# A change to a kernel

A Trainium2 kernel in raw Bass. Each change is traced through the code before it is run; then its result is given, and at the end why.

## The inputs

From the reference program:

~~~python
D_MODEL = 1024
BATCH = 1
SEQ = 256
DEPTH = 2
D_MIX = D_MODEL
DIFF_HEADS = 4
DIFF_QK_DIM = D_MIX // 16
DIFF_V_DIM = 2 * DIFF_QK_DIM
RET_HEADS = 4
RET_K_DIM = D_MIX // 16
RET_V_DIM = D_MIX // 8
D_FF = ((8 * D_MODEL // 3 + 255) // 256) * 256
Q_BLOCK = 128
RET_CHUNK = 128
NORM_EPS = 1e-6
HALF_STEP = 0.5
LAMBDA_INIT_STD = 0.1
DIFF_QK_W = DIFF_HEADS * 2 * DIFF_QK_DIM
DIFF_V_W = DIFF_HEADS * DIFF_V_DIM
RET_QK_W = RET_HEADS * RET_K_DIM
RET_V_W = RET_HEADS * RET_V_DIM
IN_COLS = 2 * DIFF_QK_W + DIFF_V_W + 2 * RET_QK_W + 2 * RET_V_W
OUT_ROWS = DIFF_V_W + RET_V_W
kernel_name = 'hymba_diffattn_retention_macaron'
_drawn_inputs = setup_inputs
def setup_inputs(seed: int = 0) -> dict:
    key = jax.random.key(seed)
    ks = jax.random.split(key, 20)
    f32 = jnp.float32
    def normal(k, shape, scale):
        return jax.random.normal(k, shape, f32) * scale
    def gain(k, shape):
        return 1.0 + 0.02 * jax.random.normal(k, shape, f32)
    return {
        'x': normal(ks[0], (BATCH, SEQ, D_MODEL), 1.0),
        'norm_ffn1': gain(ks[1], (DEPTH, D_MODEL)),
        'w1_gate': normal(ks[2], (DEPTH, D_MODEL, D_FF), D_MODEL ** -0.5),
        'w1_up': normal(ks[3], (DEPTH, D_MODEL, D_FF), D_MODEL ** -0.5),
        'w1_down': normal(ks[4], (DEPTH, D_FF, D_MODEL), D_FF ** -0.5),
        'norm_mix': gain(ks[5], (DEPTH, D_MODEL)),
        'w_in': normal(ks[6], (DEPTH, D_MODEL, IN_COLS), D_MODEL ** -0.5),
        'lambda_q1': normal(ks[7], (DEPTH, DIFF_QK_DIM), LAMBDA_INIT_STD),
        'lambda_k1': normal(ks[8], (DEPTH, DIFF_QK_DIM), LAMBDA_INIT_STD),
        'lambda_q2': normal(ks[9], (DEPTH, DIFF_QK_DIM), LAMBDA_INIT_STD),
        'lambda_k2': normal(ks[10], (DEPTH, DIFF_QK_DIM), LAMBDA_INIT_STD),
        'diff_subln': gain(ks[11], (DEPTH, DIFF_V_DIM)),
        'w_out': normal(ks[12], (DEPTH, OUT_ROWS, D_MODEL), OUT_ROWS ** -0.5),
        'norm_ffn2': gain(ks[13], (DEPTH, D_MODEL)),
        'w2_gate': normal(ks[14], (DEPTH, D_MODEL, D_FF), D_MODEL ** -0.5),
        'w2_up': normal(ks[15], (DEPTH, D_MODEL, D_FF), D_MODEL ** -0.5),
        'w2_down': normal(ks[16], (DEPTH, D_FF, D_MODEL), D_FF ** -0.5),
        'norm_final': gain(ks[17], (D_MODEL,)),
    }
def setup_inputs(seed=0):
    import zlib
    import numpy as np
    out = dict(_drawn_inputs(seed))
    spreads = {}
    factors = {'norm_ffn1': 3.58,
     'lambda_q2': 4.459,
     'diff_subln': 13.26,
     'norm_ffn2': 5.569,
     'norm_final': 8.251}
    for name, (base, spread) in spreads.items():
        noise = np.random.default_rng([zlib.crc32(name.encode()), seed]).standard_normal(out[name].shape)
        drawn = base * np.exp(spread * noise) if base else spread * noise
        out[name] = __import__('jax').numpy.asarray(drawn.astype(out[name].dtype))
    for name, factor in factors.items():
        out[name] = (out[name] * factor).astype(out[name].dtype)
    return out
~~~

## The kernel

This version passes the check below. Parts that the changes do not touch are left out, as marked.

~~~python
from contextlib import ExitStack
import numpy as np
import concourse.bass as bass
from concourse import mybir
F32 = mybir.dt.float32
F32R = mybir.dt.float32r
BF16 = mybir.dt.bfloat16
U16 = mybir.dt.uint16
ALU = mybir.AluOpType
ACT = mybir.ActivationFunctionType
P = 128
D, SEQ, DEPTH = 1024, 256, 2
TT = SEQ // P
KT = D // P
# ... lines 15 to 17 left out
HEADS = 4
QK = D // 16
V = 2 * QK
EPS = 1e-6
MASKED = -3.0e38
SCALE = QK ** -0.5
PIECE = 2048
RAW, SLOTS = 3, 6
AHEAD = 2
FFN_PIECES = 3 * STEPS
# ... lines 28 to 34 stand in the diff
assert LP % SLOTS == 0 and STEPS % 2 == 1
LOOPED = (STEPS - 5) // 2
W0 = 2 * (PROJ - 1) + 4
SLOPES = [2.0 ** (-8.0 * (h + 1) / HEADS) for h in range(HEADS)]
LOG_DECAY = [float(np.log(1.0 - 2.0 ** (-5.0 - h))) for h in range(HEADS)]
LOG_SCALE = float(np.log(SCALE))
FAR = 3.0e38
LAM_INIT = [0.8 - 0.6 * float(np.exp(-0.3 * l)) for l in range(DEPTH)]
def build(nc, x_in, norm_ffn1, w1_gate, w1_up, w1_down, norm_mix, w_in, lam_q1, lam_k1, lam_q2, lam_k2,
          subln, w_out, norm_ffn2, w2_gate, w2_up, w2_down, norm_final, out):
    ctx = ExitStack()
    with ctx:
        def sb(name, shape, dt=F32):
            return ctx.enter_context(nc.sbuf_tensor(name, shape, dt))
        def sem(name):
            return ctx.enter_context(nc.semaphore(name))
        raw = sb("raw", [P, RAW, PIECE])
        w_hi = sb("w_hi", [P, SLOTS, PIECE], F32R)
        w_lo = sb("w_lo", [P, SLOTS, PIECE], F32R)
        x = sb("x", [P, TT, D])
        wide = sb("wide", [P, TT, D])
        xT_hi = sb("xT_hi", [P, KT, SEQ], F32R)
        xT_lo = sb("xT_lo", [P, KT, SEQ], F32R)
        aT_hi = sb("aT_hi", [P, 4, SEQ], F32R)
        aT_lo = sb("aT_lo", [P, 4, SEQ], F32R)
        gT = sb("gT", [P, 3 * DEPTH * KT])
        hid = sb("hid", [P, 1024])
        silu_g = hid[:, 0:512].rearrange("p (t n) -> p t n", t=TT)
        hidden = hid[:, 512:1024].rearrange("p (t n) -> p t n", t=TT)
        dv = sb("dv", [P, TT, 512])
        rqk = sb("rqk", [P, TT, 512])
        rv = sb("rv", [P, TT, 512])
        gate = sb("gate", [P, TT, 512])
        qT = sb("qT", [P, HEADS, SEQ])
        kT = sb("kT", [P, HEADS, SEQ])
        rT = sb("rT", [P, 4, SEQ])
        bias8 = sb("bias8", [P, HEADS, SEQ])
        decay = sb("decay", [P, HEADS, SEQ])
        ident = sb("ident", [P, P])
        probs_back = sb("probs_back", [P, 768])
# ... lines 75 to 84 left out
        gsub = sb("gsub", [P, V])
# ... lines 86 to 96 left out
        junk = rT[:, :, :].rearrange("p a n -> p (a n)")
        dq_dk = wide
        gain_rows = rv[0:3 * DEPTH * KT, 0, 0:P]
        gain = gate[:, :, :].rearrange("p t n -> p (t n)")
        def z(h, c, a, b):
            o = ((h % 2) * 2 + c) * 384
            return wide[:, :, :].rearrange("p t n -> p (t n)")[:, o + a:o + b]
        def probsT(h, a, b):
# ... lines 105 to 120 stand in the diff
        tp = [ctx.enter_context(nc.psum_tensor(f"tp{i}", [P, 512], F32)) for i in range(2)]
        raw_loaded = [sem(f"raw_loaded{i}") for i in range(RAW)]
        x_loaded = [sem(f"x_loaded{i}") for i in range(TT)]
        x_half_loaded = [sem(f"x_half_loaded{i}") for i in range(TT)]
        gains_loaded, gT_psum, gT_done = sem("gains_loaded"), sem("gT_psum"), sem("gT_done")
        half_loaded = [sem(f"half_loaded{i}") for i in range(AHEAD)]
        hi_half, lo_half = sem("hi_half"), sem("lo_half")
        lam_sums = sem("lam_sums")
        lam_loaded, gain_loaded, out_stored = (sem(n) for n in ("lam_loaded", "gain_loaded", "out_stored"))
        consts_made, pool_steps, decay_exp, lam_steps, lam_exped = (sem(n) for n in ("consts_made", "pool_steps", "decay_exp", "lam_steps", "lam_exped"))
        hi_done = sem("hi_done")
        lo_done = sem("lo_done")
        slot_free = sem("slot_free")
        acc_ready, x_new, xg_done, sq_done, rstd_done, xT_psum, xT_hi_done, xT_lo_done = (
            sem(n) for n in ("acc_ready", "x_new", "xg_done", "sq_done", "rstd_done", "xT_psum", "xT_hi_done", "xT_lo_done"))
        rstd_tmp, normed, x_first_hi, half_sq_done, eps_added = sem("rstd_tmp"), sem("normed"), sem("x_first_hi"), sem("half_sq_done"), sem("eps_added")
        gu_ready, silu_done, hidden_done, aT_read = (sem(n) for n in ("gu_ready", "silu_done", "hidden_done", "aT_read"))
        blocks_done, rows_out, rows_in, dT_hi_done, dT_lo_done = (sem(n) for n in ("blocks_done", "rows_out", "rows_in", "dT_hi_done", "dT_lo_done"))
        last_blocks_done, hT_hi_done, hT_lo_done = (sem(n) for n in ("last_blocks_done", "hT_hi_done", "hT_lo_done"))
        last_out, last_in = [sem(f"last_out{i}") for i in range(TT)], [sem(f"last_in{i}") for i in range(TT)]
# ... lines 141 to 147 stand in the diff
        probsT_done, pv_ready, o_sq_done, o_rstd_done, o_done = (
            sem(n) for n in ("probsT_done", "pv_ready", "o_sq_done", "o_rstd_done", "o_done"))
        ret_ready, retT_done, ro_ready, ro_sq_done, ro_rstd_done, ro_done = (
            sem(n) for n in ("ret_ready", "retT_done", "ro_ready", "ro_sq_done", "ro_rstd_done", "ro_done"))
        head_tmp = sem("head_tmp")
        end_sq_done, end_steps, end_summed, end_rstd_done, end_scaled = (sem(n) for n in ("end_sq_done", "end_steps", "end_summed", "end_rstd_done", "end_scaled"))
        mT_psum, mT_hi_done, mT_lo_done = sem("mT_psum"), sem("mT_hi_done"), sem("mT_lo_done")
        layer_vals, scores_seen = sem("layer_vals"), sem("scores_seen")
# ... lines 156 to 158 left out
        def _(sp):
            sp.sem_inc(lo_done, RAW)
            def load_x(tt, half):
                cols = slice(half * 512, (half + 1) * 512)
                sp.dma_start(x[:, tt, cols], x_in[0, tt * P:(tt + 1) * P, cols]).then_inc((x_half_loaded, x_loaded)[half][tt], 16)
            load_x(0, 0)
            def load(layer, it, pos, srcs, n=PIECE):
                sp.wait_ge(lo_done, LP * layer + SLOTS * it + pos + 1)
                dst = raw[:, pos % RAW, 0:n]
                for half, src in enumerate(srcs):
# ... lines 169 to 174 left out
                    sp.dma_start(d, src).then_inc(raw_loaded[pos % RAW], 16)
            def ffn(layer, base, wg, wu, wd):
# ... lines 177 to 181 left out
                def load_first():
                    for pos in range(AHEAD):
                        sp.wait_ge(lo_done, LP * layer + pos + 1)
                        for part, loaded in enumerate((half_loaded, raw_loaded)):
                            dst = raw[:, pos, part * 1024:(part + 1) * 1024].rearrange("p (k g n) -> p k g n", k=2, g=2)
                            for g, w in enumerate((wg, wu)):
                                rows = slice(pos * 512 + part * 256, pos * 512 + (part + 1) * 256)
                                sp.dma_start(dst[:, :, g, :], w[layer, rows, 0:CH].rearrange("(k p) n -> p k n", p=P)).then_inc(loaded[pos], 16)
# ... lines 190 to 232 left out
        def _(pool):
            def entry(q, tt):
                pool.wait_ge(sq_done, TT * q + tt + 1)
                nc.gpsimd.tensor_scalar(tmp[:, tt:tt + 1], ssq[:, tt:tt + 1], 1.0 / D, EPS, ALU.mult, ALU.add).then_inc(rstd_tmp, 1)
# ... lines 237 to 280 left out
            pairs = lams.rearrange("p (m b) (l n) -> p m b l n", b=2, l=DEPTH)
            dots = pairs[:, :, 0, :, :]
            nc.gpsimd.tensor_tensor(dots, dots, pairs[:, :, 1, :, :], ALU.mult).then_inc(lam_sums, 1)
            for i in range(6):
                n = QK >> (i + 1)
                dst = dots[:, :, :, 0:n] if n > 1 else lam_dot.rearrange("p (l m n) -> p m l n", m=2, n=1)
# ... lines 287 to 316 left out
        def _(act):
# ... lines 318 to 358 left out
            def ffn(layer, f, base):
# ... lines 360 to 370 left out
                def send(m, par):
                    act.wait_ge(blocks_done, 2 * m + 2)
                    act.dma_start(bounce[par, :, :, :], blocks[par][:, :, :, :, :].rearrange("p q t k n -> p q (t k n)")).then_inc(rows_out, 16)
                def fetch(m, par, guard=True):
                    act.wait_ge(rows_out, 16 * m + 16)
                    if guard:
                        act.wait_ge(dT_lo_done, 2 * m)
                    for q in range(4):
                        act.dma_start(hidT[32 * q:32 * q + 32, :, :, :, :].rearrange("c b t k n -> c b (t k n)"),
                                      bounce[par, :, q, :].rearrange("(b c) n -> c b n", b=4)).then_inc(rows_in, 16)
                def turned_hi(m, par, tt):
                    act.wait_ge(rows_in, 64 * m + 64)
                    nc.scalar.activation(aT_hi[:, 2 * par:2 * par + 2, tt * P:(tt + 1) * P].rearrange("p k (b n) -> p k b n", b=4),
                                         hidT[:, :, tt, :, :].rearrange("p b k n -> p k b n"), ACT.Copy).then_inc(dT_hi_done, 1)
# ... lines 385 to 394 left out
                def last_hi(tt):
                    act.wait_ge(last_in[tt], 64 * i + 64)
                    nc.scalar.activation(aT_hi[:, 0:2, tt * P:(tt + 1) * P].rearrange("p k (b n) -> p k b n", b=4),
                                         last_hidT[:, :, tt, :, :].rearrange("p b k n -> p k b n"), ACT.Copy).then_inc(hT_hi_done, 1)
# ... lines 399 to 443 left out
            def head_squares(n, src, done):
                dst, half = h_ssq[:, 4 * n:4 * n + 4], n % 2
                for i in range(4):
                    ins = nc.scalar.activation(junk[:, (4 * half + i) * P:(4 * half + i + 1) * P], src[:, i * P:(i + 1) * P], ACT.Square, accum_out=dst[:, i:i + 1])
                ins.then_inc(done, 1)
            def mixer(layer):
                def read_proj(c, tt, dst, func=ACT.Copy):
                    if tt == 0:
                        act.wait_ge(proj_ready, PROJ * layer + c + 1)
                    else:
                        act.wait_ge(slot_free, SLOTS + LP * layer + MIX0 + (2 * c + 2 if c < PROJ - 1 else W0))
                    nc.scalar.activation(dst, gu[tt][:, :], func, scale=rstd[:, tt:tt + 1]).then_inc(proj_read, 1)
                def exps(h):
                    act.wait_ge(negmax_done, HEADS * layer + h + 1)
                    for t, (a, b) in enumerate(((0, 256), (256, 384))):
                        for c in range(2):
                            i = (h % 2) * 4 + 2 * t + c
                            ins = nc.scalar.activation(z(h, c, a, b), z(h, c, a, b), ACT.Exp, bias=nmx[:, i:i + 1],
                                                       accum_out=sums[:, i:i + 1])
                    ins.then_inc(exp_done, 1)
                def send_probs(pair):
                    act.wait_ge(probs_blocked, 4 * layer + 2 * pair + 2)
                    act.dma_start(probs_bounce[pair, :, :, :].rearrange("p q n -> p (q n)"),
                                  probs_blocks(pair).rearrange("p q h i n -> p (q h i n)")).then_inc(p_out, 16)
                def fetch_probs(pair):
                    act.wait_ge(p_out, 16 * (2 * layer + pair + 1))
                    act.wait_ge(probsT_done, HEADS * layer + 2 * pair)
                    for q in range(4):
                        act.dma_start(probs_back[32 * q:32 * q + 32, :].rearrange("c (b n) -> c b n", b=4),
                                      probs_bounce[pair, :, q, :].rearrange("(b c) n -> c b n", b=4)).then_inc(p_in, 16)
                def read_probsT(h):
# ... lines 475 to 483 stand in the diff
                    act.wait_ge(turned_blocks, 6 * layer + n + 1)
                    act.dma_start(turn_bounce[n, :, :, :].rearrange("p q n -> p (q n)"),
                                  turn_blocks(n).rearrange("p q i n -> p (q i n)")).then_inc(done, 16)
                def fetch(n, back, done):
                    for q in range(4):
                        act.dma_start(back[32 * q:32 * q + 32, :].rearrange("c (b n) -> c b n", n=P),
                                      turn_bounce[n:n + 2, :, q, :].rearrange("t (b c) n -> c (t b) n", b=4)).then_inc(done, 16)
# ... lines 491 to 563 stand in the diff
                              norm.rearrange("l (k p) -> (l k) p", p=P)).then_inc(gains_loaded, 16)
            act.wait_ge(pool_steps, 5)
            for h in range(HEADS):
                nc.scalar.activation(decay[:, h, :], decay[:, h, :], ACT.Exp, bias=log_scale, scale=LOG_DECAY[h]).then_inc(decay_exp, 1)
            def first_x_hi(tt, half, bank):
                act.wait_ge(gT_done, 1)
                act.wait_ge(xT_psum, tt + 2 * half + 1)
                for k in range(4):
                    kt = 4 * half + k
                    ins = nc.scalar.activation(xT_hi[:, kt, tt * P:(tt + 1) * P], bank[:, k * P:(k + 1) * P], ACT.Copy, scale=gT[:, kt:kt + 1])
# ... lines 574 to 581 left out
            first_x_hi(1, 0, acc[0])
# ... lines 583 to 612 left out
            nc.scalar.activation(x[:, 1, 512:1024], wide[:, 1, 512:1024], ACT.Copy, scale=end_rstd[:, 1:2]).then_inc(end_scaled, 1)
# ... lines 614 to 616 left out
        def _(dve):
# ... lines 618 to 641 left out
            def lo_of(dst, src, hi, done):
                nc.vector.tensor_tensor(dst, src, hi.bitcast(F32), ALU.subtract).then_inc(done, 1)
            def residual(q, tt, factor, used):
                for half in range(2):
# ... lines 646 to 650 left out
                    nc.vector.scalar_tensor_tensor(x[:, tt, cols], acc[2 * tt + half][:, :], factor, x[:, tt, cols],
                                                   ALU.mult, ALU.add).then_inc(x_new, 1)
# ... lines 653 to 667 left out
            def ffn(layer, f, base):
# ... lines 669 to 677 left out
                def to_blocks(e, m, par, tt, guard=True):
                    dve.wait_ge(hidden_done, e + tt + 1)
                    if guard:
                        dve.wait_ge(rows_out, 16 * m - 16)
                    nc.vector.transpose(blocks[par][:, :, tt, :, :].rearrange("p q k n -> p k q n"),
                                        hidden[:, tt, :].rearrange("p (k q n) -> p k q n", k=2, q=4)).then_inc(blocks_done, 1)
# ... lines 684 to 739 left out
            def mixer(layer):
                def prep(pos, n=PIECE):
                    split_lo(layer, MIX0 + pos, 0, n)
                def to_blocks(n, read, src):
                    dve.wait_ge(proj_read, 2 * PROJ * layer + read)
                    nc.vector.transpose(turn_blocks(n).rearrange("p q i n -> p i q n"),
                                        src.rearrange("p (i q n) -> p i q n", i=4, q=4)).then_inc(turned_blocks, 1)
                def turned(n, landed, dst, done):
                    dve.wait_ge(landed, 64 * layer + 64)
                    nc.vector.tensor_copy(dst.rearrange("p i (b n) -> p i b n", b=4),
                                          turn_back(n).rearrange("p b i n -> p i b n")).then_inc(done, 1)
                def probs_to_blocks(h):
                    dve.wait_ge(probs_done, 2 * (HEADS * layer + h) + 2)
                    nc.vector.transpose(probs_blocks(h // 2)[:, :, h % 2, :, :].rearrange("p q i n -> p i q n"),
                                        z(h, 0, 0, 384).rearrange("p (i q n) -> p i q n", i=3, q=4)).then_inc(probs_blocked, 1)
                def biased_max(h):
                    dve.wait_ge(scores_ready, HEADS * layer + h + 1)
                    dve.sem_inc(scores_seen, 1)
                    dve.wait_ge(consts_made, 2)
                    for t, (a, b) in enumerate(((0, 256), (256, 384))):
                        for c in range(2):
                            i = (h % 2) * 4 + 2 * t + c
                            nc.vector.tensor_tensor_reduce(
                                out=z(h, c, a, b), in0=acc[2 * (h % 2) + c][:, a:b], in1=bias8[:, h, SEQ - (b - a):SEQ],
                                scale=SCALE, scalar=MASKED, op0=ALU.add, op1=ALU.max,
                                accum_out=mx[:, i:i + 1]).then_inc(max_done, 1)
                    hs = slice((h % 2) * 4, (h % 2) * 4 + 4)
                    dve.wait_ge(max_done, 4 * (HEADS * layer + h + 1))
                    nc.vector.tensor_scalar(nmx[:, hs], mx[:, hs], -1.0, None, ALU.mult).then_inc(negmax_done, 1)
                def probs(h):
# ... lines 770 to 775 left out
                    nc.vector.tensor_scalar(odd, odd, neg_lam, None, ALU.mult).then_inc(rec_steps, 1)
                    for t, (a, b) in enumerate(((0, 256), (256, 384))):
                        i = (h % 2) * 4 + 2 * t
                        nc.vector.tensor_scalar(z(h, 0, a, b), z(h, 0, a, b), rec[:, i:i + 1], None, ALU.mult).then_inc(probs_part, 1)
                    dve.wait_ge(rec_steps, 2 * g + 2)
                    for t, (a, b) in enumerate(((0, 256), (256, 384))):
                        i = (h % 2) * 4 + 2 * t + 1
                        dve.wait_ge(probs_part, 2 * g + t + 1)
                        nc.vector.scalar_tensor_tensor(z(h, 0, a, b), z(h, 1, a, b), rec[:, i:i + 1], z(h, 0, a, b),
                                                       ALU.mult, ALU.add).then_inc(probs_done, 1)
                def diff_norm(pair, src):
                    dve.wait_ge(o_rstd_done, 2 * layer + pair + 1)
                    for t in range(TT):
                        for hh in range(2):
                            i = 2 * t + hh
                            ins = nc.vector.scalar_tensor_tensor(
# ... lines 792 to 851 stand in the diff
                                                             gate[:, tt, vs], ALU.mult, ALU.mult)
                    ins.then_inc(ro_done, 1)
                prep(14)
# ... lines 855 to 866 stand in the diff
            dve.wait_ge(gT_done, 1)
            dve.wait_ge(xT_psum, 1)
            nc.vector.tensor_tensor(xT_hi[:, 0:4, 0:P], tp[0][:, :].rearrange("p (k n) -> p k n", k=4),
                                    gT[:, 0:4].unsqueeze(2).broadcast_to([P, 4, P]), ALU.mult).then_inc(x_first_hi, 1)
            def first_x_lo(tt, half, bank, when, count):
                dve.wait_ge(when, count)
                for k in range(4):
                    kt, ts = 4 * half + k, slice(tt * P, (tt + 1) * P)
                    ins = nc.vector.scalar_tensor_tensor(xT_lo[:, kt, ts], bank[:, k * P:(k + 1) * P], gT[:, kt:kt + 1],
                                                         xT_hi[:, kt, ts].bitcast(F32), ALU.mult, ALU.subtract)
                ins.then_inc(xT_lo_done, 1)
            first_x_lo(0, 0, tp[0], x_first_hi, 1)
            split_first_lo(0, 0, [0])
            first_x_lo(1, 0, acc[0], xT_hi_done, 2)
            split_first_lo(0, 0, [1])
            first_x_lo(0, 1, tp[1], xT_hi_done, 3)
            split_first_lo(0, 1, [0])
            first_x_lo(1, 1, acc[1], xT_hi_done, 4)
# ... lines 885 to 901 left out
            for tt in range(TT):
                residual(q, tt, 0.5, LP * DEPTH)
                for half in range(2):
                    cols = slice(half * 512, (half + 1) * 512)
                    dve.wait_ge(x_new, 4 * q + 2 * tt + half + 1)
                    nc.vector.tensor_tensor(wide[:, tt, cols], x[:, tt, cols], gain[:, cols], ALU.mult).then_inc(xg_done, 1)
                dve.wait_ge(end_rstd_done, tt + 1)
                dve.wait_ge(xg_done, 4 * q + 2 * tt + 2)
                for half in range(2 - tt):
                    cols = slice(half * 512, (half + 1) * 512)
                    nc.vector.tensor_scalar(x[:, tt, cols], wide[:, tt, cols], end_rstd[:, tt:tt + 1], None, ALU.mult).then_inc(normed, 1)
        @block.tensor
        def _(pe):
# ... lines 915 to 993 left out
            def add_rows(layer, it, tt, pos, src_hi, src_lo, k0, first=False, last=False, hook=None):
                if tt == 0:
                    piece_ready(layer, pos, it)
                slot = pos % SLOTS
                for half in range(2):
                    if hook and half:
                        hook()
                    for k in range(2):
                        cs, ts = slice(k * D + half * 512, k * D + (half + 1) * 512), slice(tt * P, (tt + 1) * P)
                        ins = three(acc[2 * tt + half][:, :], src_hi[:, k0 + k, ts], src_lo[:, k0 + k, ts],
                                    w_hi[:, slot, cs], w_lo[:, slot, cs], first and k == 0, last and k == 1)
                    if (tt, half) == (1, 1):
                        ins.then_inc(slot_free, 1)
                    elif last:
                        ins.then_inc(acc_ready, 1)
                return ins
# ... lines 1010 to 1076 left out
            def mixer(layer):
                q = 3 * layer + 1
                n_read = 2 * PROJ * layer
                def block_of(c, tt, hook=None):
                    if c:
                        pe.wait_ge(proj_read, n_read + 2 * c - 1 + tt)
                    project(layer, 0, tt, MIX0 + 2 * c, 2 if c < PROJ - 1 else 4, proj_ready, hook, None if c else q)
                def transposes(dst, srcs, done):
                    for i, src in enumerate(srcs):
                        ins = nc.tensor.transpose(dst[:, i * P:(i + 1) * P], src, ident[:, :])
                    ins.then_inc(done, 1)
                def four(src):
                    return [src[:, i * P:(i + 1) * P] for i in range(4)]
                def scores(h):
                    for a, b, qt in ((0, SEQ, 1), (SEQ, 384, 0)):
                        for c in range(2):
                            rows = slice(c * QK, (c + 1) * QK)
                            ins = nc.tensor.matmul(acc[2 * (h % 2) + c][:, a:b], qT[rows, h, qt * P:(qt + 1) * P],
                                                   kT[rows, h, 0:b - a], start=True, stop=True)
                    ins.then_inc(scores_ready, 1)
                def causal(dst, done):
                    for cols, pairs in dst:
                        for i, (blk, vt) in enumerate(pairs):
                            ins = nc.tensor.matmul(cols, blk, vt, start=i == 0, stop=i == len(pairs) - 1)
                    ins.then_inc(done, 1)
                def diff_out(pair, bank):
                    todo = []
                    for t in range(TT):
                        for hh in range(2):
                            h = 2 * pair + hh
                            vs = slice(h * V, (h + 1) * V)
                            pairs = [(probsT(h, 256, 384), dv[:, 0, vs])] if t == 0 else \
                                [(probsT(h, 0, 128), dv[:, 0, vs]), (probsT(h, 128, 256), dv[:, 1, vs])]
                            todo.append((bank[:, (2 * t + hh) * V:(2 * t + hh + 1) * V], pairs))
                    causal(todo, pv_ready)
                block_of(0, 0, lambda: enter_T(q, 1))
                block_of(0, 1)
                for c in (1, 2):
# ... lines 1115 to 1170 stand in the diff
            pe.sem_inc(slot_free, SLOTS)
            def warm(n):
                for _ in range(n):
                    nc.tensor.transpose(gu[1][:, 0:P], ident[:, :], ident[:, :])
            pe.wait_ge(consts_made, 1)
            warm(16)
            pe.wait_ge(gains_loaded, 16 * 3)
            n = 3 * DEPTH * KT
            nc.tensor.transpose(gu[0][:, 0:n], gain_rows, ident[0:n, 0:n]).then_inc(gT_psum, 1)
# ... lines 1180 to 1185 left out
            first_x_T(0, 0, tp[0])
# ... lines 1187 to 1193 left out
def kernel(**inputs):
# ... lines 1195 to 1200 left out
    for name in _INS:
        a = _np.ascontiguousarray(inputs[name])
        arrays[f"in_{name}_dram"] = a
        args.append(nc.dram_tensor(f"in_{name}_dram", a.shape, _mybir.dt.from_np(a.dtype), kind="ExternalInput").ap())
# ... lines 1205 to 1208 left out
~~~

## The check

Each version is built for the chip and then run in the instruction-level simulator with its race detector on. The run must end, and the outputs must be finite and agree with the reference within bounds. A version can fail by a data race, a semaphore race, a deadlock, NaN or inf, wrong values, a read of memory that it has not written, or a refusal by the build. The simulator fills memory that was never written with NaN and refuses most reads of bytes that still belong to an earlier tile. The race detector takes semaphore waits and drains, with what follows from them, as order. Queue order serves between TensorE's matmuls and transposes, except in the row-tile case below; on another engine it does not order a compute instruction's write after an earlier compute instruction's read, whatever the distance. It also counts as data races, when nothing orders them, two engines on one PSUM bank and 32-partition quadrant, reads included; two matmuls from different row tiles of one tiling mode into one bank and quadrant; and two Pool instructions in which different Q7 cores both read or both write the same 16 partitions, the cores being counted from each operand's start partition. A wait on an engine's compute instruction covers its earlier compute instructions. Most reads of SBUF or PSUM bytes last written under another tensor's name are refused, padding included.

## Change 1, to the kernel above

~~~diff
--- before.py
+++ after.py
@@ -28,7 +28,7 @@
 PROJ = 6
 MIX_PIECES = 2 * (PROJ - 1) + 4 + 4
 MIX0 = FFN_PIECES
-BLOCK_COLS = (0, 1, 3, 4, 5, 2)
+BLOCK_COLS = (3, 0, 1, 5, 4, 2)
 OUT_ROWS = (2, 3, 0, 1)
 FFN2 = MIX0 + MIX_PIECES
 LP = FFN2 + FFN_PIECES
@@ -105,16 +105,16 @@
             t = (qT, kT)[h % 2]
             return t[:, 2 * (h // 2):2 * (h // 2) + 2, :].rearrange("p a n -> p (a n)")[:, a:b]
         def turn_blocks(n):
-            t = (rv[:, 0, :], rv[:, 1, :], dv[:, 0, :], dv[:, 1, :], wide[:, 1, 0:512], wide[:, 1, 512:1024])[n]
+            t = (rv, dv, wide)[n // 2][:, n % 2, 0:512]
             return t.rearrange("p (q i n) -> p q i n", q=4, i=4)
         def turn_back(n):
-            t = gate[:, n, :] if n < 2 else hid[:, n % 2 * 512:(n % 2 + 1) * 512]
+            t = dv[:, n % 2, :] if n >= 4 else hid[:, n % 2 * 512:(n % 2 + 1) * 512]
             return t.rearrange("p (b i n) -> p b i n", b=4, i=4)
         def probs_blocks(pair):
-            t = (rqk, dv)[pair]
+            t = (dv, rqk)[pair]
             return t[:, :, :].rearrange("p t n -> p (t n)")[:, 0:768].rearrange("p (q h i n) -> p q h i n", q=4, h=2, i=3)
         def retT(h, a, b):
-            t = hid[:, :] if h < 2 else rqk[:, :, :].rearrange("p t n -> p (t n)")
+            t = (hid, probs_back)[h // 2]
             return t[:, (h % 2) * 384 + a:(h % 2) * 384 + b]
         acc = [ctx.enter_context(nc.psum_tensor(f"acc{i}", [P, 512], F32)) for i in range(4)]
         gu = [ctx.enter_context(nc.psum_tensor(f"gu{i}", [P, 512], F32)) for i in range(2)]
@@ -141,7 +141,7 @@
         proj_ready, proj_read = sem("proj_ready"), sem("proj_read")
         turned_blocks, probs_blocked = sem("turned_blocks"), sem("probs_blocked")
         q_out, k_out, q_in, k_in, r_in, p_out, p_in = (sem(n) for n in ("q_out", "k_out", "q_in", "k_in", "r_in", "p_out", "p_in"))
-        r_out = [sem(f"r_out{i}") for i in range(TT)]
+        r_out = sem("r_out")
         q_turned, k_turned, r_turned = (sem(n) for n in ("q_turned", "k_turned", "r_turned"))
         scores_ready, max_done, negmax_done, exp_done, rec_steps, probs_part, probs_done = (
             sem(n) for n in ("scores_ready", "max_done", "negmax_done", "exp_done", "rec_steps", "probs_part", "probs_done"))
@@ -475,9 +475,9 @@
                     act.wait_ge(p_in, 64 * (2 * layer + h // 2 + 1))
                     nc.scalar.activation(probsT(h, 0, 384).rearrange("p (i b n) -> p i b n", i=3, b=4),
                                          probs_back[:, :].rearrange("p (b h i n) -> p h i b n", b=4, h=2, i=3)[:, h % 2, :, :, :], ACT.Copy).then_inc(probsT_done, 1)
-                def mixed_hi(n, dst, src):
+                def mixed_hi(n, dst, src, k=4):
                     act.wait_ge(mT_psum, 4 * layer + n + 1)
-                    nc.scalar.activation(dst, src[:, :].rearrange("p (k n) -> p k n", k=4), ACT.Copy).then_inc(mT_hi_done, 1)
+                    nc.scalar.activation(dst, src[:, :].rearrange("p (k n) -> p k n", k=k), ACT.Copy).then_inc(mT_hi_done, 1)
                 def prep(pos, n=PIECE):
                     split_hi(layer, MIX0 + pos, 0, n)
                 def send(n, done):
@@ -491,73 +491,72 @@
                 act.wait_ge(rstd_done, TT * (3 * layer + 1) + TT)
                 prep(2)
                 prep(3)
-                read_proj(0, 0, dq_dk[:, 0, 0:512])
+                read_proj(0, 0, rqk[:, 0, :])
+                send(0, r_out)
+                read_proj(0, 1, rqk[:, 1, :])
+                send(1, r_out)
                 prep(4)
-                send(0, q_out)
-                read_proj(0, 1, dq_dk[:, 1, 0:512])
                 prep(5)
-                send(1, q_out)
-                read_proj(1, 0, dq_dk[:, 0, 512:1024])
+                read_proj(1, 0, dq_dk[:, 0, 0:512])
+                act.wait_ge(r_out, 32 * (layer + 1))
+                fetch(0, hid, r_in)
                 prep(6)
-                send(2, k_out)
-                read_proj(1, 1, dq_dk[:, 1, 512:1024])
+                send(2, q_out)
+                read_proj(1, 1, dq_dk[:, 1, 0:512])
+                prep(7)
+                send(3, q_out)
+                read_proj(2, 0, dq_dk[:, 0, 512:1024])
+                send(4, k_out)
+                prep(8)
+                read_proj(2, 1, dq_dk[:, 1, 512:1024])
+                send(5, k_out)
                 act.wait_ge(q_out, 32 * (layer + 1))
-                fetch(0, gate[:, :, :].rearrange("p t n -> p (t n)"), q_in)
-                prep(7)
-                send(3, k_out)
-                read_proj(2, 0, rqk[:, 0, :])
-                prep(8)
-                send(4, r_out[0])
+                act.wait_ge(r_turned, 2 * (layer + 1))
+                fetch(2, hid, q_in)
+                prep(9)
+                read_proj(3, 0, gate[:, 0, :], ACT.Silu)
                 act.wait_ge(k_out, 32 * (layer + 1))
-                fetch(2, hid, k_in)
-                read_proj(2, 1, rqk[:, 1, :])
-                prep(9)
-                send(5, r_out[1])
-                read_proj(3, 0, rv[:, 0, :])
+                fetch(4, dv[:, :, :].rearrange("p t n -> p (t n)"), k_in)
+                prep(10, PIECE // 2)
+                prep(11, PIECE // 2)
+                read_proj(3, 1, gate[:, 1, :], ACT.Silu)
+                prep(12, PIECE // 2)
+                prep(13, PIECE // 2)
                 act.wait_ge(lam_sums, 7)
                 own = bass.ds(2 * layer, 2)
                 nc.scalar.activation(lam_exp[:, own], lam_dot[:, own], ACT.Exp).then_inc(lam_exped, 1)
-                prep(10, PIECE // 2)
-                for tt in range(TT):
-                    act.wait_ge(r_out[tt], 16 * (layer + 1))
-                act.wait_ge(k_turned, 2 * (layer + 1))
-                fetch(4, hid, r_in)
+                read_proj(4, 0, rv[:, 0, :])
                 exps(0)
                 exps(1)
-                read_proj(3, 1, rv[:, 1, :])
-                prep(11, PIECE // 2)
+                prep(14)
+                read_proj(4, 1, rv[:, 1, :])
                 send_probs(0)
-                prep(12, PIECE // 2)
                 exps(2)
                 exps(3)
-                fetch_probs(0)
-                read_proj(4, 0, gate[:, 0, :], ACT.Silu)
-                read_proj(4, 1, gate[:, 1, :], ACT.Silu)
-                prep(13, PIECE // 2)
-                read_probsT(0)
-                read_probsT(1)
                 for tt in range(TT):
                     act.wait_ge(ro_ready, 2 * layer + tt + 1)
                     head_squares(2 + tt, tp[tt], ro_sq_done)
                 send_probs(1)
-                prep(14)
+                fetch_probs(0)
+                read_proj(5, 0, dv[:, 0, :])
+                for tt in range(TT):
+                    mixed_hi(tt, aT_hi[:, :, tt * P:(tt + 1) * P], tp[tt])
+                read_probsT(0)
+                read_probsT(1)
                 fetch_probs(1)
-                read_proj(5, 0, dv[:, 0, :])
+                read_proj(5, 1, dv[:, 1, :])
                 prep(15)
-                for tt in range(TT):
-                    mixed_hi(tt, aT_hi[:, :, tt * P:(tt + 1) * P], tp[tt])
                 read_probsT(2)
                 read_probsT(3)
-                read_proj(5, 1, dv[:, 1, :])
-                for tt in range(TT):
-                    act.wait_ge(ro_rstd_done, 2 * layer + tt + 1)
-                    act.wait_ge(pv_ready, 2 * layer + tt + 1)
-                    head_squares(tt, gu[tt], o_sq_done)
+                act.wait_ge(pv_ready, 2 * layer + 1)
+                head_squares(0, gu[0], o_sq_done)
                 prep(16)
+                act.wait_ge(pv_ready, 2 * layer + 2)
+                head_squares(1, gu[1], o_sq_done)
                 prep(17)
-                mixed_hi(2, xT_hi[:, 4:8, 0:P], tp[0])
+                mixed_hi(2, xT_hi[:, 4:6, :], tp[0], 2)
                 ahead(layer, FFN2, [0])
-                mixed_hi(3, xT_hi[:, 4:8, P:SEQ], tp[1])
+                mixed_hi(3, xT_hi[:, 6:8, :], tp[1], 2)
                 ahead(layer, FFN2, [1])
             for i, norm in enumerate((norm_ffn1, norm_mix, norm_ffn2)):
                 act.dma_start(gain_rows[i * DEPTH * KT:(i + 1) * DEPTH * KT, :],
@@ -792,60 +791,54 @@
                                 dv[:, t, (2 * pair + hh) * V:(2 * pair + hh + 1) * V], src[:, i * V:(i + 1) * V],
                                 h_rstd[:, 4 * pair + i:4 * pair + i + 1], gsub[:, :], ALU.mult, ALU.mult)
                     ins.then_inc(o_done, 1)
-                def mixed_lo(n, dst, hi, src):
+                def mixed_lo(n, dst, hi, src, k=4):
                     dve.wait_ge(mT_hi_done, 4 * layer + n + 1)
-                    lo_of(dst, src[:, :].rearrange("p (k n) -> p k n", k=4), hi, mT_lo_done)
+                    lo_of(dst, src[:, :].rearrange("p (k n) -> p k n", k=k), hi, mT_lo_done)
                 prep(2)
                 prep(3)
-                to_blocks(0, 1, dq_dk[:, 0, 0:512])
+                to_blocks(0, 1, rqk[:, 0, :])
+                to_blocks(1, 2, rqk[:, 1, :])
                 prep(4)
-                to_blocks(1, 2, dq_dk[:, 1, 0:512])
                 prep(5)
-                to_blocks(2, 3, dq_dk[:, 0, 512:1024])
+                to_blocks(2, 3, dq_dk[:, 0, 0:512])
                 prep(6)
-                to_blocks(3, 4, dq_dk[:, 1, 512:1024])
+                to_blocks(3, 4, dq_dk[:, 1, 0:512])
                 prep(7)
-                to_blocks(4, 5, rqk[:, 0, :])
-                for tt in range(TT):
-                    turned(tt, q_in, qT[:, :, tt * P:(tt + 1) * P], q_turned)
+                to_blocks(4, 5, dq_dk[:, 0, 512:1024])
+                for tt in range(TT):
+                    turned(tt, r_in, rT[:, :, tt * P:(tt + 1) * P], r_turned)
                 prep(8)
-                to_blocks(5, 6, rqk[:, 1, :])
-                for tt in range(TT):
-                    turned(2 + tt, k_in, kT[:, :, tt * P:(tt + 1) * P], k_turned)
+                to_blocks(5, 6, dq_dk[:, 1, 512:1024])
                 prep(9)
-                biased_max(0)
-                dve.wait_ge(r_out[0], 16 * (layer + 1))
-                biased_max(1)
+                for tt in range(TT):
+                    turned(2 + tt, q_in, qT[:, :, tt * P:(tt + 1) * P], q_turned)
+                dve.wait_ge(q_turned, 2 * layer + 2)
+                dve.wait_ge(decay_exp, HEADS)
+                for h in range(HEADS):
+                    dve.wait_ge(ret_ready, HEADS * layer + h + 1)
+                    nc.vector.tensor_tensor(retT(h, 0, SEQ), acc[h][:, 0:SEQ], decay[:, h, :], ALU.mult)
+                    nc.vector.tensor_tensor(retT(h, SEQ, 384), acc[h][:, SEQ:384], decay[:, h, 0:P], ALU.mult).then_inc(retT_done, 1)
+                prep(10, PIECE // 2)
+                prep(11, PIECE // 2)
+                for tt in range(TT):
+                    turned(4 + tt, k_in, kT[:, :, tt * P:(tt + 1) * P], k_turned)
+                prep(12, PIECE // 2)
+                prep(13, PIECE // 2)
                 dve.wait_ge(lam_exped, layer + 1)
                 nc.vector.tensor_tensor(neg_lam, lam_exp[:, bass.ds(2 * layer + 1, 1)], lam_exp[:, bass.ds(2 * layer, 1)],
                                         ALU.subtract).then_inc(layer_vals, 1)
                 dve.wait_ge(layer_vals, 3 * layer + 2)
                 nc.vector.tensor_tensor(neg_lam, neg_lam, neg_init[:, bass.ds(layer, 1)], ALU.add).then_inc(layer_vals, 1)
                 dve.wait_ge(layer_vals, 3 * layer + 3)
-                prep(10, PIECE // 2)
-                for h in (0, 1):
-                    probs(h)
-                    probs_to_blocks(h)
-                for h in (2, 3):
-                    biased_max(h)
-                for tt in range(TT):
-                    turned(4 + tt, r_in, rT[:, :, tt * P:(tt + 1) * P], r_turned)
-                prep(11, PIECE // 2)
-                dve.wait_ge(decay_exp, HEADS)
-                dve.wait_ge(p_out, 16 * (2 * layer + 1))
-                for h in range(HEADS):
-                    dve.wait_ge(ret_ready, HEADS * layer + h + 1)
-                    nc.vector.tensor_tensor(retT(h, 0, SEQ), acc[h][:, 0:SEQ], decay[:, h, :], ALU.mult)
-                    nc.vector.tensor_tensor(retT(h, SEQ, 384), acc[h][:, SEQ:384], decay[:, h, 0:P], ALU.mult).then_inc(retT_done, 1)
-                prep(12, PIECE // 2)
-                for h in (2, 3):
-                    probs(h)
-                    probs_to_blocks(h)
-                prep(13, PIECE // 2)
-                dve.wait_ge(ro_ready, 2 * layer + 2)
+                for pair in range(2):
+                    for h in (2 * pair, 2 * pair + 1):
+                        biased_max(h)
+                    for h in (2 * pair, 2 * pair + 1):
+                        probs(h)
+                        probs_to_blocks(h)
                 for tt in range(TT):
                     dve.wait_ge(ro_rstd_done, 2 * layer + tt + 1)
-                    dve.wait_ge(proj_read, 2 * PROJ * layer + 9 + tt)
+                    dve.wait_ge(proj_read, 2 * PROJ * layer + 7 + tt)
                     for h in range(HEADS):
                         vs = slice(h * V, (h + 1) * V)
                         ins = nc.vector.scalar_tensor_tensor(rv[:, tt, vs], tp[tt][:, vs], h_rstd[:, 8 + 4 * tt + h:9 + 4 * tt + h],
@@ -855,12 +848,12 @@
                 for tt in range(TT):
                     mixed_lo(tt, aT_lo[:, :, tt * P:(tt + 1) * P], aT_hi[:, :, tt * P:(tt + 1) * P], tp[tt])
                 prep(15)
+                diff_norm(0, gu[0])
                 prep(16)
-                for pair in range(2):
-                    diff_norm(pair, gu[pair])
-                mixed_lo(2, xT_lo[:, 4:8, 0:P], xT_hi[:, 4:8, 0:P], tp[0])
+                diff_norm(1, gu[1])
+                mixed_lo(2, xT_lo[:, 4:6, :], xT_hi[:, 4:6, :], tp[0], 2)
                 prep(17)
-                mixed_lo(3, xT_lo[:, 4:8, P:SEQ], xT_hi[:, 4:8, P:SEQ], tp[1])
+                mixed_lo(3, xT_lo[:, 6:8, :], xT_hi[:, 6:8, :], tp[1], 2)
                 ahead(layer, FFN2)
             dve.wait_ge(gT_psum, 1)
             nc.vector.tensor_copy(gT[:, :], gu[0][:, 0:3 * DEPTH * KT]).then_inc(gT_done, 1)
@@ -1115,56 +1108,58 @@
                     block_of(c, 0)
                     block_of(c, 1)
                 block_of(3, 0)
-                pe.wait_ge(q_turned, 2 * layer + 2)
-                pe.wait_ge(k_turned, 2 * layer + 2)
-                scores(0)
-                scores(1)
-                block_of(3, 1)
-                for h in (2, 3):
-                    pe.wait_ge(negmax_done, HEADS * layer + h - 1)
-                    scores(h)
-                block_of(4, 0)
                 pe.wait_ge(r_turned, 2 * layer + 2)
-                pe.wait_ge(negmax_done, HEADS * layer + 4)
                 for h in range(HEADS):
                     rows = slice((h % 2) * QK, (h % 2 + 1) * QK)
                     nc.tensor.matmul(acc[h][:, 0:SEQ], rT[rows, 2 + h // 2, 0:P], rT[rows, h // 2, :], start=True, stop=True)
                     nc.tensor.matmul(acc[h][:, SEQ:384], rT[rows, 2 + h // 2, P:SEQ], rT[rows, h // 2, P:SEQ],
                                      start=True, stop=True).then_inc(ret_ready, 1)
+                block_of(3, 1)
+                block_of(4, 0)
+                pe.wait_ge(retT_done, HEADS * layer + 4)
+                pe.wait_ge(q_turned, 2 * layer + 2)
+                pe.wait_ge(k_turned, 2 * layer + 2)
+                scores(0)
+                scores(1)
                 block_of(4, 1)
-                pe.wait_ge(proj_read, n_read + 8)
-                pe.wait_ge(retT_done, HEADS * layer + 4)
-                for t in range(TT):
-                    todo = []
-                    for h in range(HEADS):
-                        vs = slice(h * V, (h + 1) * V)
-                        pairs = [(retT(h, 0, 128), rv[:, 0, vs])] if t == 0 else \
-                            [(retT(h, 128, 256), rv[:, 0, vs]), (retT(h, 256, 384), rv[:, 1, vs])]
-                        todo.append((tp[t][:, vs], pairs))
-                    causal(todo, ro_ready)
-                block_of(5, 0)
+                for h in (2, 3):
+                    pe.wait_ge(negmax_done, HEADS * layer + h - 1)
+                    scores(h)
+                def ret_out():
+                    pe.wait_ge(proj_read, n_read + 10)
+                    for t in range(TT):
+                        todo = []
+                        for h in range(HEADS):
+                            vs = slice(h * V, (h + 1) * V)
+                            pairs = [(retT(h, 0, 128), rv[:, 0, vs])] if t == 0 else \
+                                [(retT(h, 128, 256), rv[:, 0, vs]), (retT(h, 256, 384), rv[:, 1, vs])]
+                            todo.append((tp[t][:, vs], pairs))
+                        causal(todo, ro_ready)
                 def ro_T():
                     for tt in range(TT):
                         pe.wait_ge(ro_done, 2 * layer + tt + 1)
                         transposes(tp[tt], four(rv[:, tt, :]), mT_psum)
-                def diff_T(tt):
-                    pe.wait_ge(o_done, 2 * layer + 2)
-                    transposes(tp[tt], four(dv[:, tt, :]), mT_psum)
+                def diff_T(pair):
+                    pe.wait_ge(o_done, 2 * layer + pair + 1)
+                    transposes(tp[pair], [dv[:, tt, (2 * pair + k) * P:(2 * pair + k + 1) * P] for k in range(2) for tt in range(TT)], mT_psum)
+                def diff_of(pair):
+                    pe.wait_ge(probsT_done, HEADS * layer + 2 * pair + 2)
+                    diff_out(pair, gu[pair])
+                block_of(5, 0, ret_out)
                 block_of(5, 1, ro_T)
                 pe.wait_ge(mT_lo_done, 4 * layer + 1)
                 add_rows(layer, 0, 0, MIX0 + W0, aT_hi, aT_lo, 0, first=True)
                 pe.wait_ge(proj_read, n_read + 12)
-                for pair in range(2):
-                    pe.wait_ge(probsT_done, HEADS * layer + 2 * pair + 2)
-                    diff_out(pair, gu[pair])
+                diff_of(0)
                 pe.wait_ge(mT_lo_done, 4 * layer + 2)
                 add_rows(layer, 0, 1, MIX0 + W0, aT_hi, aT_lo, 0, first=True)
+                diff_of(1)
                 add_rows(layer, 0, 0, MIX0 + W0 + 1, aT_hi, aT_lo, 2)
-                diff_T(0)
-                add_rows(layer, 0, 1, MIX0 + W0 + 1, aT_hi, aT_lo, 2, hook=lambda: diff_T(1))
-                for tt in range(TT):
-                    pe.wait_ge(mT_lo_done, 4 * layer + tt + 3)
+                add_rows(layer, 0, 1, MIX0 + W0 + 1, aT_hi, aT_lo, 2, hook=lambda: diff_T(0))
+                diff_T(1)
+                for tt in range(TT):
                     for w in range(2):
+                        pe.wait_ge(mT_lo_done, 4 * layer + w + 3)
                         if tt and w:
                             enter_T(q + 1, 0)
                         add_rows(layer, 0, tt, MIX0 + W0 + 2 + w, xT_hi, xT_lo, 4 + 2 * w, last=w == 1)
~~~

### Trace

1. The hunks in order.
 - `BLOCK_COLS` becomes (3,0,1,5,4,2). Blocks c=0..5 now carry the columns formerly of rqk, dq, dk, gate, rv and dv.
 - `turn_blocks` pairs use rv, dv and wide[:, t, 0:512]. `turn_back` uses hid for n<4 and dv for n=4,5. `probs_blocks` is (dv, rqk). `retT` heads 2,3 move to `probs_back`.
 - `r_out` becomes one semaphore.
 - `mixed_hi` gains k.
 - ACT mixer order: r turn first, then q, then k. Both probability sends now precede `fetch_probs(0)`. The ACT waits on `ro_rstd_done` go.
 - DVE: `mixed_lo` gains k. Retention is scaled before softmax. The waits on `r_out[0]`, `p_out` and `ro_ready` go. `proj_read` +9+tt becomes +7+tt.
 - DVE: `diff_norm` interleaves with prep, and layouts become xT[:, 4:6] and xT[:, 6:8].
 - PE: retention products come first, `ret_out` is a hook, and `diff_T` and `diff_of` are per pair.

2. Do columns match destinations? Old indices: 0 to dq, 1 to dk, 3 to rqk, 4 to rv, 5 to gate with Silu, 2 to dv. New reads: c=0 to `rqk`, c=1 to dq_dk first half, c=2 to second half, c=3 to gate with `ACT.Silu`, c=4 to rv, c=5 to dv. They match.

3. `to_blocks(4, 5, dq_dk[:, 0, 512:1024])` writes wide[:,0,0:512], which `to_blocks(2)` read on the same engine. Is that write after read ordered? It waits for proj_read 5. That increment is `read_proj(2, 0)`, which ACT issues after `send(2, q_out)` waited for turned_blocks 3. Ordered. For n=5, proj_read 6 follows send(4), which waited for turned_blocks 5. Ordered too.

4. The single `r_out`: two sends add 32 and the wait is `r_out, 32 * (layer + 1)`, the full total (32, then 64). The fetch into hid follows turned_blocks 2, so the FFN's DVE reads of hid are past. `fetch(2, hid, q_in)` waits for `r_turned, 2 * (layer + 1)`, so hid is free.

5. `fetch(4, dv...)` overwrites dv, the source of sends 2 and 3. ACT waited for `q_out, 32 * (layer + 1)` before it. K data is covered by the k_out wait. `probs_to_blocks(0)` overwrites dv after scores_ready, which needs k_turned 2. Closed.

6. `retT` in hid: DVE waits for `q_turned, 2 * layer + 2`, so the q turn's reads are complete. In probs_back, heads 2,3 take 768 columns, exactly its width. PE reads them in `ret_out`. ACT waits for ro_ready 2 before `fetch_probs(0)` writes there. Closed.

7. Banks: retention products fill acc[0..3]. `scores(0)` waits for retT_done 4. `scores(2)` waits for negmax_done 1, after acc[0..1] were read. `add_rows` comes after ro_done, which covers all `biased_max` reads. Orderly.

8. z reuse: `biased_max(2)` writes z(0), read by the transpose for h=0. `probs_to_blocks(1)` waited for probs_done 4, a DVE instruction later than that transpose, so it is covered. z(1) is covered by max_done 12 before `biased_max(3)`.

9. Deadlock? PE at block 4,1 needs proj_read 8, scores(0) and k_turned. None needs a later PE instruction. ACT `prep(14)` needs piece 8's slot, freed by block 4,1. PE's `ret_out` needs proj_read 10, which ACT gives after exps(0), exps(1) and prep(14). DVE's rv product needs ro_ready through ACT. Pieces 10 to 13 are prepared before softmax on both engines. No cycle appears.

10. The removed waits on DVE: `dve.wait_ge(ro_ready, 2 * layer + 2)`. The product for tt=0 writes rv[:, 0, vs]. In `ret_out`, t=1 still reads `(retT(h, 128, 256), rv[:, 0, vs])`. What now orders that write after the t=1 matmuls? The wait is `ro_rstd_done, 2 * layer + 1`, whose ACT input `head_squares(2, tp[0], ro_sq_done)` waited only for ro_ready 2·layer+1. proj_read +7 is earlier still. The Pool lines between ro_sq_done and ro_rstd_done are left out. If Pool serves tt=0 by itself, as the counts suggest, a data race on rv remains. If Pool waits for both, it closes. The printed lines leave it open.

11. The ACT order of the probability traffic: `send_probs(0)`, exps(2), exps(3), head squares, `send_probs(1)`, then `fetch_probs(0)`. Each send adds 16 to `p_out`. The fetch waits for `p_out, 16 * (2 * layer + pair + 1)`: 16 in layer 0, with 32 possible from two transfers. The old order had fetch 0 before send 1, so 16 could only mean transfer 0.

12. Does another wait prove send 0 complete before send 1 is issued? Send 1 waits for `probs_blocked` 4, which is DVE work. DVE's `p_out` wait was removed with the old retention block. The waits on ACT between are negmax_done and ro_ready, and neither hangs on p_out. The Trainium skill's DMA page says that transfers on one queue are not ordered in completion. It says too that two in flight on one semaphore can jointly fill a count before the first has landed. So 16 can consist of partial increments of both.

13. The consequence: fetch 0 reads `probs_bounce[0]`, and `read_proj(5, 0, dv[:, 0, :])` overwrites dv, which send 0 still may read. Layer 1 repeats it with 48 against 64. `fetch_probs(1)` waits for 32, a full total, and is sound. p_in is sound: `read_probsT(0)` waits for 64 before fetch 1 is issued.

14. Remaining places. `diff_out(1)` reads dv columns 256:512 while `diff_norm(0)` writes 0:256; they are disjoint. `diff_T` lists k outer and tt inner, so two k rows of 256 columns fit `xT_hi[:, 4:6, :]` with k=2. `add_rows` w=0 uses rows 4,5 and waits for mT_lo_done 3; w=1 uses 6,7 and waits for 4. junk half 0 is reused after pv_ready, which follows probsT_done from ACT. The gate product waits for proj_read 7+tt, right for c=3.

15. Weighing: values and progress look right. Two ordering faults stand. The p_out one rests wholly on printed lines: a wait for 16 that increments of two unordered transfers can meet. The rv one depends on unprinted Pool lines and occurs at about the same moment. The forecast is a semaphore race at `fetch_probs(0)`, with a data race on rv as the nearest alternative.

Verdict before the run: it fails with a semaphore race (chance of passing: 13 in 100).

### Result

The version failed with a data race.

~~~text
RaceCondition: Single-core race (core 0)
WRITE(rv) without proper synchronization with prior op READ(rv) which is PE instruction #1130, but this WRITE is only synchronized with PE instructions through #1129.
Prior Instruction I-4924 :  PE Matmult out=[dt.float32@tp1_set:[[512, 128], [1, 128]]] in=[dt.float32@rv_set:[[1024, 128], [1, 128]], dt.float32@hid_set+128:[[1024, 128], [1, 128]]] start_tensor_calc=True stop_tensor_calc=False tile_size=(128, 128) tile_position=(0, 0) 
Current Instruction I-2913 : DVE TensorScalarPtr wait:S[proj_read]>=7 out=[dt.float32@rv_set:[[1024, 128], [1, 128]]] in=[dt.float32@tp0_set:[[512, 128], [1, 128]], dt.float32@hn_set+40:[[48, 128], [1, 1]], dt.float32@gate_set:[[1024, 128], [1, 128]]] op0=AluOpType.mult reverse0=False op1=AluOpType.mult reverse1=False apply_transpose=False is_tensor_scalar_addr=False is_scalar_tensor_tensor=True is_tensor_tensor_scan=False negate_second_output=False 
~~~

## Trying a fix

Step 10 found it. DVE's tt=0 product into rv overtakes PE #1130, the t=1 matmul of `ret_out` with `hid_set+128`; DVE is ordered only through #1129. `ro_ready` 2 must return before the loop. The `p_out` ambiguity of steps 11 to 13 is mended by fetching pair 0 before sending pair 1.

~~~diff
--- before.py
+++ after.py
@@ -537,6 +537,6 @@
                     act.wait_ge(ro_ready, 2 * layer + tt + 1)
                     head_squares(2 + tt, tp[tt], ro_sq_done)
+                fetch_probs(0)
                 send_probs(1)
-                fetch_probs(0)
                 read_proj(5, 0, dv[:, 0, :])
                 for tt in range(TT):
@@ -837,4 +837,5 @@
                         probs(h)
                         probs_to_blocks(h)
+                dve.wait_ge(ro_ready, 2 * layer + 2)
                 for tt in range(TT):
                     dve.wait_ge(ro_rstd_done, 2 * layer + tt + 1)
~~~

`ro_ready` reaches 2 per layer on the last t=1 matmul, so every retention read of rv precedes the first product. PE gives it before `ro_T` needs `ro_done`, so no cycle forms. With fetch 0 first, its `p_out` wait can be met by transfer 0 alone, and ACT has already seen `ro_ready` 2 before it writes `probs_back`. The main risk is another race that this one hid, perhaps touching left-out lines. Chance of passing: 80 in 100.

The patched version passed the check.

The run confirms that the patched version passes; it was not run on a chip. The restored `ro_ready` wait cures the rv race. It gives up only the overlap of DVE's tt=0 product with the t=1 matmuls. The fetch swap was not tested alone, and no run reported `p_out`. It gives up having both sends before the fetch; a wait for `p_out` at `16 * (2 * layer + 1)` before `send_probs(1)` would keep that.

## Why change 1 failed

The deciding rule is in the message: DVE must be synchronised with PE through the instruction that reads, and an increment from the t=0 group does not cover the t=1 group. The Trainium skill's overview agrees that engines are ordered only by semaphores. Before the change, DVE waited for `ro_ready` 2.

The hazard is real on a chip. Whether it would bite was not run.

The trace in hindsight. Step 10 found the exact pair, then stopped at "The printed lines leave it open", and step 15 ranked it second. The counts leaned further: ACT squares each `tp[tt]` after its own `ro_ready` count, and DVE waits for `ro_rstd_done` tt by tt. A deleted explicit wait for both halves had no printed replacement. Only the unprinted Pool lines could have closed it, and the message shows they do not.

Step 15 puts `p_out` first because that fault rests wholly on printed lines, which bears on how certain the fault is and not on which one is reported first. Its forecast of a semaphore race was wrong: the run reported the data race. ACT issues the head squares that feed the rv write before `send_probs(1)`.

Steps 11 and 12 hold by the code and the DMA page: a wait for 16 can be met by parts of two transfers. No run reported this fault. The patched version does not have it, since `fetch_probs(0)` waits for its count before ACT issues `send_probs(1)`.

To carry over. When a change deletes a wait for both halves of a PE product and leaves per-half waits, check whether the second half still reads the buffer that the first half's consumer overwrites. If two faults stand, order them by tracing which instructions lead to each.
